# A change to a kernel

A Trainium2 kernel in raw Bass. Each change is traced through the code before it is run; then its result is given, and at the end why.

## The inputs

From the reference program:

~~~python
D_MODEL = 1024
BATCH = 1
SEQ = 256
DEPTH = 1
CTX_LEN = 256
GRID_W = 64
D_MIX = D_MODEL
RW_WIDTH = D_MIX // 2
RW_HEAD = 64
RW_HEADS = RW_WIDTH // RW_HEAD
DECAY_LORA = 64
AAA_LORA = 64
MLA_WIDTH = D_MIX - RW_WIDTH
MLA_HEADS = 8
QK_NOPE = 64
QK_ROPE = 32
QK_DIM = QK_NOPE + QK_ROPE
V_HEAD = MLA_WIDTH // MLA_HEADS
Q_LORA = 384
KV_LORA = 256
AXIS_DIM = QK_ROPE // 2
ROPE_THETA = 10000.0
Q_BLOCK = 128
NORM_EPS = 1e-6
LNX_EPS = 64e-5
ATTN_SCALE = QK_DIM ** -0.5
N_SHIFT = 3 * RW_WIDTH + 2 * DECAY_LORA + 2 * AAA_LORA
MLA_LAT = Q_LORA + KV_LORA + QK_ROPE
D_IN = N_SHIFT + RW_WIDTH + MLA_LAT + MLA_WIDTH
SPLITS = (N_SHIFT, N_SHIFT + RW_WIDTH, N_SHIFT + RW_WIDTH + MLA_LAT)
DEPTH_2 = 2
CHUNK = 64
N_META = 16
N_HEADS = 8
N_KV_HEADS = 2
HEAD_DIM = 128
KV_GROUP = N_HEADS // N_KV_HEADS
ATTN_WIDTH = N_HEADS * HEAD_DIM
IDX_HEADS = 8
IDX_DIM = 64
TOPK_MAX = 256
Q_BLOCK_2 = 64
RNN_WIDTH = D_MODEL
RNN_BLOCKS = 8
RNN_BLOCK_DIM = RNN_WIDTH // RNN_BLOCKS
def setup_inputs(seed=0):
    out = dict(first_inputs(seed))
    for name, value in second_inputs(seed + 1).items():
        if name != "x":
            out[name + "_2"] = value
    return out
def setup_inputs(seed=0):
    import zlib
    import numpy as np
    out = dict(_drawn_inputs(seed))
    spreads = {}
    factors = {'rw_w2': 7.85,
     'rw_a0': 3.393,
     'rw_kk': 3.256,
     'rw_ka': 3.158,
     'rw_lnx_g': 2.97,
     'rw_lnx_b': 4.525,
     'mla_q_norm_g': 8.0,
     'mla_kv_norm_g': 5.397,
     'mix_norm_g_2': 2.793,
     'q_norm_g_2': 8.0,
     'k_norm_g_2': 8.0,
     'rnn_ba_2': 8.0,
     'rnn_bx_2': 8.0,
     'conv_dw_b_2': 4.258,
     'conv_ln_g_2': 6.856,
     'conv_ln_b_2': 6.216,
     'ffn_norm_g_2': 4.344}
    for name, (base, spread) in spreads.items():
        noise = np.random.default_rng([zlib.crc32(name.encode()), seed]).standard_normal(out[name].shape)
        drawn = base * np.exp(spread * noise) if base else spread * noise
        out[name] = jnp.asarray(drawn.astype(out[name].dtype))
    for name, factor in factors.items():
        out[name] = (out[name] * factor).astype(out[name].dtype)
    return out
~~~

## The kernel

This version passes the check below. Parts that the changes do not touch are left out, as marked.

~~~python
from contextlib import ExitStack
import numpy as np
import concourse.bass as bass
from concourse import mybir
F32 = mybir.dt.float32
ALU = mybir.AluOpType
ACT = mybir.ActivationFunctionType
AX_X = mybir.AxisListType.X
P = 128
D = 1024
KD = D // P
TX = 256
T1 = 2 * TX
META = 16
T2 = TX + META
# ... lines 16 to 22 left out
IDX_SCALE = 512 ** -0.5
TOPK = 64
BIG = 1e30
TAKEN = -3e38
LAYERS = 2
FT = 22
RING = 4
SLOT = 2048
ARENA = 39168
ADA, WIN, UQ, UKV, WO1, R1 = 0, 12, 26, 28, 29, 33
# ... lines 33 to 42 stand in the diff
FIRST_QUERY = [META, META + 64, META + 192]
def key_tiles(t):
    return [(at, min(n, KEYS[t] - at)) for at, n in KT if at < KEYS[t]]
CONST0 = [("ident", 128), ("ones", 128)]
CONST1 = [("blk", 128), ("perm32", 32), ("mcos", TX), ("msin", TX), ("mask", 256),
          ("lev", 384), ("restart", T1)]
CONST2 = [("perm128", 128), ("perm64", 128), ("cosa", T2), ("sina", T2), ("cosi", T2), ("sini", T2),
          ("adm", 3 * T2)]
PARAM1 = [("norm_g", 8), ("ada_b", 24), ("c", 16), ("mu", 28), ("w0", 8), ("a0", 8), ("kk", 4), ("ka", 4),
          ("rk", 4), ("lnx_g", 4), ("lnx_b", 4), ("q_g", 3), ("kv_g", 2), ("final_g", 8)]
PARAM2 = [("mix_g", 8), ("q_g", 1), ("k_g", 1), ("conv_w", 32), ("conv_b", 8), ("ba", 8), ("bx", 8),
          ("lam", 8), ("dw_w", 248), ("dw_b", 8), ("ln_g", 8), ("ln_b", 8), ("ffn_g", 8)]
def total(spec):
    return sum(n for _, n in spec)
def place(spec, name):
    at = 0
# ... lines 59 to 67 left out
def build(nc, x_h, const0_h, const1_h, const2_h, param1_h, param2_h, meta_h, w1_h, w2_h, out_h):
    with ExitStack() as ctx:
# ... lines 70 to 73 left out
        PS = ctx.enter_context(nc.psum_tensor("PS", [P, 8, 512], F32))
        ring = sb("ring", [P, RING, SLOT])
# ... lines 76 to 81 left out
        arena = sb("arena", [P, ARENA])
# ... lines 83 to 88 left out
        def cut(base, *shape):
            n = int(np.prod(shape))
            assert base + n <= ARENA, (base, n)
            return shaped(arena[:, base:base + n], *shape)
# ... lines 93 to 96 left out
        def const(buffer, spec, name, *shape):
            at, n = place(spec, name)
            return shaped(buffer[:, at:at + n], *(shape or (n,)))
        ident, ones = const(c0, CONST0, "ident"), const(c0, CONST0, "ones")
# ... lines 101 to 122 left out
        SH = cut(8448, 14, T1)
# ... lines 124 to 143 left out
        ST, US, SP = cut(29952, 2, 2, 4, CH), cut(6912, 2, 4, CH), cut(7424, 2, 4, CH)
# ... lines 145 to 151 left out
        adm = const(cst, CONST2, "adm", 3, T2)
        q2 = [{n: const(par2[:, l, :], PARAM2, n) for n, _ in PARAM2} for l in range(LAYERS)]
        conv_w = [const(par2[:, l, :], PARAM2, "conv_w", KD, 4) for l in range(LAYERS)]
        dw_w = [const(par2[:, l, :], PARAM2, "dw_w", KD, 31) for l in range(LAYERS)]
        NT = cut(0, KD, T2)
        AT = cut(0, KD, T2)
        QIb = cut(2176, 4, T2)
        KIb = cut(3264, T2)
        Qb = cut(3536, KD, T2)
        Kb = cut(5712, 2, T2)
        Vb = cut(6256, 3, 256)
        XR = cut(7024, KD, T2 + 3)
        YG = cut(9224, KD, T2)
        CVA = cut(11400, KD, T2 + 30)
        CVG = cut(13816, KD, T2)
        GT = cut(15992, 24, T2)
        FA = cut(15992, FT, T2)
        ISC = cut(22520, 2, T2)
        BI = cut(23064, 2, T2)
        SB = cut(23608, 4, T2)
        PT = cut(24696, 3, 8, T2)
        U4, RG, IG = cut(31224, KD, T2), cut(33400, KD, T2), cut(35576, KD, T2)
        TQ = cut(37752, 4, T2)
# ... lines 175 to 180 stand in the diff
        SG = cut(22520, 2, T2)
        KSW = SG[:, 0, :]
        WI, M8 = small(0, 2, 8), small(16, 8)
        WT, VR = TQ[64:72, 3, :], SB[:, 0:2, :]
        NM, SM, RSM = small(24, 4), small(28, 4), small(32, 4)
        CF, NCF, L1, L2, L3, L4 = (small(40 + 8 * i, 8) for i in range(6))
        EPSB = small(96, 1)
        CSQ = cut(11400, KD, T2)
        consts_in, consts1_in, params_in, x_in = (
            sem("consts_in"), sem("consts1_in"), sem("params_in"), sem("x_in"))
        slot_in = [sem(f"slot_in{i}") for i in range(RING)]
# ... lines 192 to 226 left out
        def slot_wait(pe, n):
            pe.wait_ge(slot_in[n % RING], 16 * (n // RING + 1))
        def halves(h):
            return slice(64 * h, 64 * h + 64)
# ... lines 231 to 236 left out
        WIN_TILES = []
# ... lines 238 to 248 left out
        def keep_mla(act, j):
# ... lines 250 to 253 left out
            nc.scalar.activation(PTM[:, h % 2, :, P * t:P * t + P],
                                 PS[:, 6 + j % 2, :].rearrange("p (s q) -> p s q", s=4),
                                 ACT.Copy).then_inc(mpt_kept, 1)
# ... lines 257 to 266 left out
        def mla_out(dve, h):
            dve.wait_ge(mo_made, h + 1)
            o = REST[halves(h % 2), 7 + h // 2, :]
            nc.vector.tensor_tensor(o, o, PS[halves(h % 2), h % 2, 0:TX], ALU.mult).then_inc(mo_kept, 1)
        KSQ, RSK = cut(30136, 2, T2), cut(30680, 2, T2)
        consts2_in, params2_in, fm_ready, mix_in = sem("consts2_in"), sem("params2_in"), sem("fm_ready"), sem("mix_in")
        out_in = sem("out_in")
        LAYER_COUNTS = dict(
            made=END_M, kept=END_M, gained=2 * KD, gate_scaled=2, sq=2 * KD, sums=2, root=2, normed=2 * KD, wi_made=1, wi_kept=1, v_turned=3, v_kept=3, iswap=1, iswap2=1, iroped=2, logits=4,
            relu=4, relu_used=4, u4=1, lam_exp=1, lam_one=1, lam_ln=1, coef=1, decays=1, sq_in=1, b_root=1, rnn_over=1,
# ... lines 277 to 280 left out
        L = dict(zip(LAYER_COUNTS, zeroed))
        BASE = [{name: l * n + (SPENT[i] if i < len(SPENT) else 0) for i, (name, n) in enumerate(LAYER_COUNTS.items())}
# ... lines 283 to 287 left out
        def lslot_wait(pe, l, n):
            pe.wait_ge(slot_in[slot_of(l, n) % RING], 16 * (slot_of(l, n) // RING + 1))
        def first_token(l):
            return META if l == LAYERS - 1 else 0
        def rounds(l):
            return [(t, g) for t in range(3) for g in range(2) if t or l < LAYERS - 1]
        def slot_free(sp, n):
            if n < WIN:
                sp.wait_ge(tile_made, n + 1)
            elif n < UQ:
                sp.wait_ge(tile_made, WIN + 2 * (n - WIN) + 2)
            elif n < WO1:
                sp.wait_ge(mv_made, 4)
            elif n < R1:
                sp.wait_ge(x1_made, 2 * (n - WO1) + 2)
# ... lines 303 to 312 stand in the diff
                    sp.wait_ge(L["br_made"], B["br_made"] + 2 * (i - OR_S) + 2)
                elif FF_S <= i < DN_S:
                    sp.wait_ge(L["up_made"], B["up_made"] + 2 * ((i - FF_S) // 2) + 2)
                elif i >= DN_S:
                    sp.wait_ge(L["down_used"], B["down_used"] + i - DN_S + 1)
# ... lines 318 to 324 stand in the diff
            sp.wait_ge(out_in, 16 * KD // 2)
        def tensor_layers(pe, l):
            mm = nc.tensor.matmul
            B, NW = BASE[l], slice(0, T2)
            NQ = slice(first_token(l), T2)
            def sum_tiles(src, bank, n, done):
                for k in range(n):
                    last = mm(PS[:, bank, NQ], ones, src[:, k, NQ], start=k == 0, stop=k == n - 1)
                last.then_inc(done, 1)
            def norm_sums(nth, bank, nw):
                for k in range(KD):
                    pe.wait_ge(L["sq"], B["sq"] + KD * nth + k + 1)
                    last = mm(PS[:, bank, nw], ones, SQ2[:, k, nw], start=k == 0, stop=k == KD - 1)
                last.then_inc(L["sums"], 1)
            def project(n, m, nw):
                lslot_wait(pe, l, n)
                for f in range(2):
                    if m + f >= 4:
                        pe.wait_ge(L["kept"], B["kept"] + m + f - 3)
                    for k in range(KD):
                        last = mm(PS[:, (m + f) % 4, nw], lslot(l, n, KD, 256)[:, k, P * f:P * f + P], NT[:, k, nw],
                                  start=k == 0, stop=k == KD - 1)
                    last.then_inc(L["made"], 1)
# ... lines 348 to 350 left out
            for m in range(4):
                if m % 2 == 0:
                    lslot_wait(pe, l, QI_S + m // 2)
                for k in range(KD):
                    if m == 0:
                        pe.wait_ge(L["gained"], B["gained"] + k + 1)
                    last = mm(PS[:, m, NQ], lslot(l, QI_S + m // 2, KD, 256)[:, k, P * (m % 2):P * (m % 2) + P],
                              GH[:, k, NQ], start=k == 0, stop=k == KD - 1)
                last.then_inc(L["made"], 1)
                if m == 0 and l == 0:
                    pe.wait_ge(fn_sq, KD)
                    for k in range(KD):
                        last = mm(PS[:, 4, META:T2], ones, SQ1[:, k, 0:TX], start=k == 0, stop=k == KD - 1)
                    last.then_inc(fn_sums, 1)
                if m == 0:
                    norm_sums(0, 5, NW)
            lslot_wait(pe, l, KW_S)
            w = lslot(l, KW_S, KD, 256)
            pe.wait_ge(L["kept"], B["kept"] + KI_M - 3)
            for k in range(KD):
# ... lines 371 to 386 stand in the diff
                    pe.wait_ge(L["kept"], B["kept"] + V_M + 2)
                    for t, (at, n) in enumerate(KT):
                        for g in range(2):
                            last = nc.tensor.transpose(PS[0:n, 4 + t, P * g:P * g + P], VR[:, g, at:at + n], ident)
                        last.then_inc(L["v_turned"], 1)
                if i < 3:
                    if i:
                        pe.wait_ge(L["qk_read"], B["qk_read"] + i)
                    for j in range(4 if i < 2 else 2):
                        nw = NQ if i < 2 else NW
                        last = mm(PS[:, 4 + j, nw], ones, SQ2[:, 4 * i + j, nw] if i < 2 else KSQ[:, j, :],
# ... lines 398 to 418 stand in the diff
                m = GA_M + i
# ... lines 420 to 428 stand in the diff
                first, rows = QT[t]
                if r:
                    pe.wait_ge(L["pt_kept"], B["pt_kept"] + r)
                for j in range(4):
                    last = mm(PS[0:rows, 4 + j, 0:KEYS[t]], Qb[:, 4 * g + j, first:first + rows], Kb[:, g, 0:KEYS[t]],
                              start=True, stop=True)
                last.then_inc(L["scores"], 1)
                project(GT_S + each * r, GT_M + 2 * each * r, NQ)
                pe.wait_ge(L["prob"], B["prob"] + r + 1)
                for j in range(4):
                    for s, (at, n) in enumerate(key_tiles(t)):
                        last = nc.tensor.transpose(PS[0:n, 4 + j, P * s:P * s + rows], SB[0:rows, j, at:at + n],
                                                   ident[0:rows, 0:rows])
# ... lines 442 to 444 left out
            pe.wait_ge(L["pt_kept"], B["pt_kept"] + len(R))
# ... lines 446 to 457 left out
            pe.wait_ge(L["kept"], B["kept"] + END_M)
            pe.wait_ge(L["rnn_over"], B["rnn_over"] + 1)
# ... lines 460 to 510 left out
            for i in range(FT // 2):
                lslot_wait(pe, l, DN_S + i)
# ... lines 513 to 523 left out
        def scalar_layers(act, l):
            a = nc.scalar.activation
            B, NW, q2l = BASE[l], slice(0, T2), q2[l]
            Q0 = first_token(l)
            NQ = slice(Q0, T2)
            def keep(m, out, func, src=None, nw=NQ, **more):
                act.wait_ge(L["made"], B["made"] + m + 1)
                a(out, PS[:, m % 4, nw] if src is None else src, func, **more).then_inc(L["kept"], 1)
            def inverse_root(out, sums, n, done):
                a(out, sums, ACT.Ln, bias=EPSB, scale=1.0 / n)
                nc.scalar.drain()
                a(out, out, ACT.Exp, scale=-0.5).then_inc(done, 1)
            for k in range(KD if l else 0):
                act.wait_ge(L["h_added"], BASE[l - 1]["h_added"] + k + 1)
                a(GH[:, k, :], H[:, k, :], ACT.Identity, scale=q2l["mix_g"][:, k:k + 1]).then_inc(L["gained"], 1)
                a(SQ2[:, k, :], H[:, k, :], ACT.Square).then_inc(L["sq"], 1)
            a(L1, q2l["lam"], ACT.Abs)
            nc.scalar.drain()
            a(L1, L1, ACT.Exp, scale=-1.0).then_inc(L["lam_exp"], 1)
# ... lines 543 to 549 left out
            else:
                act.wait_ge(L["sums"], B["sums"] + 1)
                inverse_root(RS2[:, 0, :], PS[:, 5, NW], D, L["root"])
            for i in range(4):
                keep(QI_M + i, QIb[:, i, NQ], ACT.Copy)
            def swap_halves(out, src, n):
                for lo in range(0, src.shape[0], 2 * n):
                    a(out[lo:lo + n], src[lo + n:lo + 2 * n], ACT.Copy, scale=-1.0)
                    last = a(out[lo + n:lo + 2 * n], src[lo:lo + n], ACT.Copy)
                return last
            act.wait_ge(L["made"], B["made"] + KI_M + 1)
            a(WT, PS[64:72, KI_M % 4, NW], ACT.Copy)
            for h in range(2):
                last = a(KIb[halves(h), :], PS[0:64, KI_M % 4, NW], ACT.Copy)
# ... lines 564 to 576 stand in the diff
            act.wait_ge(L["normed"], B["normed"] + KD)
            a(KSQ, Kb, ACT.Square)
            a(SQ2[:, :, NQ], Qb[:, :, NQ], ACT.Square).then_inc(L["qk_sq"], 1)
            for i in range(2):
                keep(V_M + i, VR[:, i, :], ACT.Copy, nw=NW)
            for i in range(8):
                if i == 7:
                    for t, (_, rows) in enumerate(KT):
                        act.wait_ge(L["v_turned"], B["v_turned"] + t + 1)
                        a(Vb[0:rows, t, :], PS[0:rows, 4 + t, 0:256], ACT.Copy).then_inc(L["v_kept"], 1)
                keep(XR_M + i, XR[:, i, 3:], ACT.Copy, nw=NW)
                if i % 2 == 0 and i < 6:
                    b = i // 2
                    act.wait_ge(L["qk_sums"], B["qk_sums"] + b + 1)
                    if b == 0:
                        act.wait_ge(L["iroped"], B["iroped"] + 1)
                    a(RS2[:, 4 * b:4 * b + 4, NQ] if b < 2 else RSK, PS[:, 4:8, NQ] if b < 2 else PS[:, 4:6, NW],
                      ACT.Ln, bias=EPSB, scale=1.0 / P).then_inc(L["qk_read"], 1)
                if i == 4:
                    nc.scalar.drain()
# ... lines 597 to 646 stand in the diff
                             accum_out=SM[0:rows, j:j + 1])
                last.then_inc(L["exp"], 1)
                for i in range(2):
                    keep(GT_M + each * r + i, GT[:, each * r + i, NQ], ACT.Sigmoid)
                act.wait_ge(L["pt_made"], B["pt_made"] + r + 1)
                for j in range(4):
                    h = 4 * g + j
                    whole = sum(n == P for _, n in key_tiles(t))
                    if whole:
                        last = a(PT[:, 0:whole, h, first:first + rows],
                                 PS[:, 4 + j, 0:P * whole].rearrange("p (s q) -> p s q", q=P), ACT.Copy)
                    for s, (_, n) in enumerate(key_tiles(t)):
                        if n < P:
                            last = a(PT[0:n, s, h, first:first + rows], PS[0:n, 4 + j, P * s:P * s + rows], ACT.Copy)
# ... lines 661 to 663 left out
            for h in range(8):
                act.wait_ge(L["o_made"], B["o_made"] + h + 1)
                a(AT[:, h, NQ], PS[:, 4 + h % 4, NQ], ACT.Copy).then_inc(L["o_kept"], 1)
            act.wait_ge(L["conv_cent"], B["conv_cent"] + 1)
            a(CSQ[:, :, NQ], CVG[:, :, NQ], ACT.Square).then_inc(L["conv_sq"], 1)
# ... lines 669 to 671 left out
            for i in range(8):
                last = a(CVG[:, i, NQ], CVG[:, i, NQ], ACT.Silu, bias=q2l["ln_b"][:, i:i + 1],
                         scale=q2l["ln_g"][:, i:i + 1])
            last.then_inc(L["conv_out"], 1)
            for k in range(KD):
                act.wait_ge(L["br_kept"], B["br_kept"] + 25 + k)
                a(GH[:, k, NQ], H[:, k, NQ], ACT.Identity, scale=q2l["ffn_g"][:, k:k + 1]).then_inc(L["gained"], 1)
                a(SQ2[:, k, NQ], H[:, k, NQ], ACT.Square).then_inc(L["sq"], 1)
            act.wait_ge(L["sums"], B["sums"] + 2)
            inverse_root(RS2[:, 0, NQ], PS[:, 4, NQ], D, L["root"])
# ... lines 682 to 684 left out
                    a(SG[:, i, NQ], SG[:, i, NQ], ACT.Silu).then_inc(L["gate_kept"], 1)
                else:
                    act.wait_ge(L["gate_made"], B["gate_made"] + i + 1)
                    act.wait_ge(L["up_kept"], B["up_kept"] + i - 1)
                    a(SG[:, i % 2, NQ], PS[:, i % 2, NQ], ACT.Silu).then_inc(L["gate_kept"], 1)
        def vector_layers(dve, l):
            v = nc.vector
            tt, ts, stt = v.tensor_tensor, v.tensor_scalar, v.scalar_tensor_tensor
            dr = v.drain
# ... lines 694 to 717 stand in the diff
            dve.wait_ge(L["lam_ln"], B["lam_ln"] + 1)
            ts(L3, L3, -1.0, None, ALU.add)
            dr()
            ts(L4, L3, 0.0, None, ALU.is_equal)
            ts(L3, L3, 1e-30, None, ALU.max)
            dr()
            v.reciprocal(L3, L3)
            tt(L2, L2, L1, ALU.mult)
            tt(L4, L4, L1, ALU.mult)
# ... lines 727 to 729 left out
            tt(L2, L2, L4, ALU.add)
# ... lines 731 to 735 left out
            ts(CF, L2, 8.0, None, ALU.mult).then_inc(L["coef"], 1)
            if l == 0:
# ... lines 738 to 744 left out
                tt(MIX[:, META:T2], MIX[:, META:T2], RSF[:, META:T2], ALU.mult).then_inc(mix_in, 1)
# ... lines 746 to 749 left out
            for k in range(KD):
                tt(NT[:, k, :], GH[:, k, :], RS2[:, 0, :], ALU.mult).then_inc(L["normed"], 1)
            tt(COSR, cosi, RS2[:, 0, :], ALU.mult)
            tt(SINR, sini, RS2[:, 0, :], ALU.mult)
            v.memset(CVA[:, :, 0:30], 0.0)
            v.memset(XR[:, :, 0:3], 0.0)
            dr()
            dve.wait_ge(L["iswap"], B["iswap"] + 1)
            tt(RL[:, :, NQ], RL[:, :, NQ], over(SINR[:, NQ], 4), ALU.mult)
            tt(QIb[:, :, NQ], QIb[:, :, NQ], over(COSR[:, NQ], 4), ALU.mult)
            dr()
            tt(QIb[:, :, NQ], QIb[:, :, NQ], RL[:, :, NQ], ALU.add).then_inc(L["iroped"], 1)
            dve.wait_ge(L["iswap2"], B["iswap2"] + 1)
            tt(KSW, KSW, sini, ALU.mult)
            tt(KIb, KIb, cosi, ALU.mult)
            dr()
# ... lines 766 to 777 stand in the diff
                nw = NQ if b < 2 else NW
                to = Qb[:, 4 * b:4 * b + 4, NQ] if b < 2 else Kb
                tt(TQ[:, 0:n, nw], TQ[:, 0:n, nw], over(sina[:, nw], n), ALU.mult)
                tt(to, to, over(cosa[:, nw], n), ALU.mult)
                dr()
                tt(to, to, TQ[:, 0:n, nw], ALU.add).then_inc(L["swap_used"], 1)
                for c in range(8):
                    last = stt(U4[:, c, :], XR[:, c, b + 1:b + 1 + T2], conv_w[l][:, c, b + 1:b + 2], U4[:, c, :],
                               ALU.mult, ALU.add)
# ... lines 787 to 835 stand in the diff
                bias = adm[0:rows, 0, 0:nk] if t == 0 else BI[:, t - 1, 0:nk]
                dve.wait_ge(L["scores"], B["scores"] + r + 1)
                if r:
                    dve.wait_ge(L["pt_made"], B["pt_made"] + r)
                s = SB[0:rows, :, 0:nk]
# ... lines 841 to 853 stand in the diff
            v = nc.vector
            tt, stt = v.tensor_tensor, v.scalar_tensor_tensor
            dr = v.drain
            B, q2l = BASE[l], q2[l]
            NQ = slice(first_token(l), T2)
            for i in range(32):
                b, f = divmod(i, 8)
                if i == 4:
                    dve.wait_ge(L["conv_sum"], B["conv_sum"] + 1)
                    stt(CVG[:, :, NQ], over(PS[:, 4, NQ], 8), -1.0 / D, CVG[:, :, NQ], ALU.mult, ALU.add
                        ).then_inc(L["conv_cent"], 1)
                if i == 9:
                    dve.wait_ge(L["conv_root"], B["conv_root"] + 1)
                    tt(CVG[:, :, NQ], CVG[:, :, NQ], over(TQ[:, 0, NQ], 8), ALU.mult).then_inc(L["conv_normed"], 1)
# ... lines 868 to 878 left out
                else:
                    tt(H[:, f, NQ], H[:, f, NQ], made, ALU.add).then_inc(L["br_kept"], 1)
            dr()
            dve.wait_ge(L["root"], B["root"] + 2)
            for i in range(FT):
                if i < 2:
                    dve.wait_ge(L["gate_made"], B["gate_made"] + i + 1)
                    tt(SG[:, i, NQ], PS[:, i, NQ], RS2[:, 0, NQ], ALU.mult).then_inc(L["gate_scaled"], 1)
                if i == 0:
                    for k in range(KD):
                        tt(NT[:, k, NQ], GH[:, k, NQ], RS2[:, 0, NQ], ALU.mult).then_inc(L["normed"], 1)
# ... lines 890 to 895 left out
            for f in range(KD):
                dve.wait_ge(L["down_made"], B["down_made"] + f + 1)
                tt(H[:, f, NQ], H[:, f, NQ], PS[:, f, NQ], ALU.add).then_inc(L["h_added"], 1)
# ... lines 899 to 920 left out
        def chunk_exps(act, n, d, bank):
# ... lines 922 to 926 left out
            nc.scalar.activation(EX[:, d], sums[:, :, 1, :], ACT.Exp, scale=DECAY).then_inc(S["exps_made"], 1)
# ... lines 928 to 935 left out
        def tensor_scan(pe):
            mm = nc.tensor.matmul
            each = [(q, h) for q in range(4) for h in range(2)]
# ... lines 939 to 1088 left out
        def scalar_scan(act):
# ... lines 1090 to 1092 left out
            def keep_first(n, d):
# ... lines 1094 to 1097 left out
                a(AS[:, d], q4(PS[:, 4 * d + 3, 0:256]), ACT.Copy).then_inc(S["a_kept"], 1)
            for d in range(2):
                keep_first(0, d)
            for n in range(NCH + 1):
                m = n - 1
                for l in range(1, 6):
                    for d in range(2):
                        if n < NCH:
                            S = SCAN[d]
                            act.wait_ge(S["p_made"], 5 * n + l)
                            a(P1[:, d], q4(PS[:, 4 * d, 0:256]), ACT.Copy).then_inc(S["p_kept"], 1)
                    if l == 1 and n < NCH:
                        for d in range(2):
# ... lines 1111 to 1114 left out
                            a(BKN[:, n % 2, d], q4(PS[:, 4 * d + 2, :]), ACT.Copy).then_inc(S["t_kept"], 1)
                    if l == 1 and m >= 0:
                        for d in range(2):
                            S = SCAN[d]
                            act.wait_ge(S["rh_made"] if m else S["v_made"], m if m else 1)
                            a(RH[:, d], q4(PS[:, 4 * d + 3, 0:256]), ACT.Copy).then_inc(S["rh_kept"], 1)
                    if l == 2 and m >= 0:
                        for d in range(2):
                            S = SCAN[d]
                            act.wait_ge(S["u_made"], m + 1)
                            a(US[:, d], q4(PS[:, 4 * d + 2, 0:256]), ACT.Copy).then_inc(S["u_kept"], 1)
# ... lines 1126 to 1128 left out
                    if l == 4 and m >= 4:
                        for d in range(2):
                            S, c = SCAN[d], chunk_at(d, m)
                            act.wait_ge(S["y_made"], m - 3)
                            a(YF[:, d, :, heads(c - 4)], q4(PS[:, 4 * d + 3, 0:256]), ACT.Copy).then_inc(S["y_kept"], 1)
# ... lines 1134 to 1153 left out
        def vector_scan(dve):
# ... lines 1155 to 1160 left out
            def first_inverse(n, d):
# ... lines 1162 to 1169 left out
                tt(zw, zw, over(eye, 8), ALU.add).then_inc(S["z_ready"], 1)
# ... lines 1171 to 1180 left out
            def widened(n, l, d):
# ... lines 1182 to 1185 left out
                tt(zw, zw, PS[:, 4 * d + 1, 0:256 * k], ALU.add).then_inc(S["z_ready"] if l < 5 else S["zf_ready"], 1)
# ... lines 1187 to 1190 left out
            def state(m, d):
# ... lines 1192 to 1195 left out
                for q in range(4):
                    made, end, to = PS[:, 4 * d + 3, heads(4 + q)], PC[:, d, q, c:c + 1], ST[:, (m + 1) % 2, d, q, :]
# ... lines 1198 to 1226 left out
        def _(sp):
            sp.dma_start(par[:, 0:total(PARAM1)], param1_h).then_inc(params_in, 16)
            sp.dma_start(c0[:, :], const0_h).then_inc(consts_in, 16)
            for n in range(R1):
                if n >= RING:
                    slot_free(sp, n - RING)
                if n == WO1:
                    sp.wait_ge(steps_over, 4)
                sp.dma_start(ring[:, n % RING, :], w1_h[STREAM[n]]).then_inc(slot_in[n % RING], 16)
                if n == WIN + 1:
                    sp.dma_start(low, w1_h[LORA, :, 0:1024]).then_inc(lora_in, 16)
                if n == 1:
                    sp.dma_start(XT, x_h).then_inc(x_in, 16)
                if n == RING - 1:
                    sp.dma_start(cst[:, 0:total(CONST1)], const1_h).then_inc(consts1_in, 16)
                    sp.dma_start(H[:, :, 0:META], meta_h).then_inc(consts2_in, 16)
                    for l in range(LAYERS):
                        sp.dma_start(par2[:, l, :], param2_h[l]).then_inc(params2_in, 16)
            sp.wait_ge(pn_var, 1)
            sp.dma_start(cst[:, 0:total(CONST2)], const2_h).then_inc(consts2_in, 16)
            sync_layers(sp)
        @block.tensor
        def _(pe):
# ... lines 1250 to 1285 left out
            for n in range(WIN, UQ):
# ... lines 1287 to 1320 left out
                for f in range(2):
                    rows, width, dst, _ = WIN_TILES[m - WIN]
                    pe.wait_ge(tile_kept, m - 3)
                    lo = T1 - width
# ... lines 1325 to 1427 left out
        def _(act):
            a = nc.scalar.activation
            def inverse_root(out, sums, n, e, done):
# ... lines 1431 to 1433 left out
                if done is not None:
                    last.then_inc(done, 1)
            act.wait_ge(params_in, 16)
            a(SC[:, :, :], c_in.rearrange("p (k c) -> p k c", c=2), ACT.Sigmoid).then_inc(c_sig, 1)
            for n in range(12):
                act.wait_ge(tile_made, n + 1)
                a(ROWS[0:2, 256 * n:256 * n + 256], PS[0:2, n % 4, 0:256], ACT.Copy).then_inc(tile_kept, 1)
# ... lines 1441 to 1461 left out
            for i, (rows, width, dst, func) in enumerate(WIN_TILES):
# ... lines 1463 to 1479 left out
                if i == 10:
# ... lines 1481 to 1483 left out
                    a(KSS, KSS, ACT.Exp, scale=-0.5).then_inc(kk_root, 1)
# ... lines 1485 to 1491 left out
                if i == 25:
# ... lines 1493 to 1495 left out
                    a(MT1[:, 0, 0:TX], MT1[:, 0, 0:TX], ACT.Exp, scale=-0.5).then_inc(lat_root, 1)
            for h in range(8):
                act.wait_ge(mq_made, h + 1)
                a(QM[0:96, h, :], PS[0:96, h % 4, 0:TX], ACT.Copy).then_inc(mq_kept, 1)
            for h in range(8):
                act.wait_ge(mk_made, h + 1)
                a(KM[0:64, h, :], PS[0:64, h % 4, :], ACT.Copy).then_inc(mk_kept, 1)
            for t in range(4):
                act.wait_ge(mv_made, t + 1)
                a(VM[:, t, :], PS[:, t, :], ACT.Copy).then_inc(mv_kept, 1)
            for i in range(NCH // 2):
                act.wait_ge(vt_made, i + 1)
                a(VT[:, 2 * i:2 * i + 2].rearrange("p n c i -> p (n c i)"), PS[:, 4 + i, :], ACT.Copy).then_inc(vt_kept, 1)
# ... lines 1509 to 1525 left out
            for k in range(KD):
                act.wait_ge(x1_kept, k + 1)
                a(GH[:, k, META:T2], XT[:, k, TX:T1], ACT.Identity, scale=FM[:, k:k + 1]).then_inc(L["gained"], 1)
                a(SQ1[:, k, 0:TX], XT[:, k, TX:T1], ACT.Square).then_inc(fn_sq, 1)
                a(SQ2[:, k, META:T2], XT[:, k, TX:T1], ACT.Square, scale=final_g[:, k:k + 1]).then_inc(L["sq"], 1)
# ... lines 1531 to 1533 left out
        def _(pool):
# ... lines 1535 to 1565 left out
        def _(dve):
            v = nc.vector
            tt, ts, stt = v.tensor_tensor, v.tensor_scalar, v.scalar_tensor_tensor
# ... lines 1569 to 1600 left out
            for j, i in enumerate(SHIFT_ORDER):
# ... lines 1602 to 1604 left out
                for e in range(2):
                    dr()
                    to = SH[:, i, :].rearrange("p (b t) -> p b t", b=2)[:, :, 1 - e:TX - e]
# ... lines 1608 to 1616 left out
                if j == 10:
                    dve.wait_ge(kk_sums, 1)
                    ts(KSS, PS[:, 4:8, :], 1e-24, None, ALU.max).then_inc(kk_var, 1)
# ... lines 1620 to 1651 left out
            for i in range(17):
                if i < 16:
# ... lines 1654 to 1656 left out
                    ts(MNEG[:, i:i + 1], MNEG[:, i:i + 1], -MLA_SCALE, None, ALU.mult).then_inc(ms_max, 1)
                if i >= 1:
# ... lines 1659 to 1662 left out
                    ts(PM[:, j % 4, :], PM[:, j % 4, :], MRS[:, j:j + 1], None, ALU.mult).then_inc(mp_ready, 1)
# ... lines 1664 to 1675 left out
            tt(y, y, sq, ALU.add).then_inc(pn_in, 1)
# ... lines 1677 to 1696 left out
            tt(GH[:, :, 0:META], H[:, :, 0:META], along(q2[0]["mix_g"], META), ALU.mult).then_inc(fm_ready, 1)
            for i in range(8):
                dve.wait_ge(x1_made, i + 1)
                stt(XT[:, i, TX:T1], PS[:, i % 4, 0:TX], MOD[:, 16 + i, 0:1], XT[:, i, TX:T1],
                    ALU.mult, ALU.add).then_inc(x1_kept, 1)
            for l in range(LAYERS):
                vector_layers(dve, l)
def layout_constants():
    i = np.arange(P)
    r64 = i % 64
    def swap(width):
        m = np.zeros((P, P), np.float32)
        half = width // 2
        for o in range(P):
            first = o % width < half
# ... lines 1712 to 1765 left out
def layout_layer(v, l):
# ... lines 1767 to 1775 left out
    at = np.cumsum([0, 1024, 256, 256, 512, 64, 8, 1024, 1024, 2048, 3072])
# ... lines 1777 to 1810 left out
~~~

## The check

Each version is built for the chip and then run in the instruction-level simulator with its race detector on. The run must end, and the outputs must be finite and agree with the reference within bounds. A version can fail by a data race, a semaphore race, a deadlock, NaN or inf, wrong values, a read of memory that it has not written, or a refusal by the build. The simulator fills memory that was never written with NaN and refuses most reads of bytes that still belong to an earlier tile.

## Change 1, to the kernel above

~~~diff
--- before.py
+++ after.py
@@ -33,10 +33,11 @@
 STREAM = [*range(12), 18, 14, 15, 12, 13, 16, 17, *range(19, 26), *range(27, 34)]
 LORA, N1 = 26, 34
 SHIFT_ORDER = (12, 13, 4, 5, 6, 7, 0, 1, 2, 3, 8, 9, 10, 11)
-(QI_S, KW_S, Q_S, K_S, V_S, XR_S, CV_S, GA_S, YG_S, GT_S, OR_S, OA_S, OC_S, WO_S, FF_S, DN_S, N2) = (
-    0, 2, 3, 7, 8, 9, 13, 21, 22, 26, 38, 42, 46, 50, 54, 76, 87)
-QI_M, KI_M, Q_M, K_M, V_M, XR_M, CV_M, GA_M, YG_M, GT_M, END_M = (
-    0, 4, 5, 13, 15, 17, 25, 41, 57, 65, 89)
+(QI_S, KW_S, CV_S, Q_S, K_S, V_S, XR_S, YG_S, GA_S, GT_S, OR_S, OA_S, OC_S, WO_S, FF_S, DN_S, N2) = (
+    0, 2, 3, 11, 15, 16, 17, 21, 25, 26, 38, 42, 46, 50, 54, 76, 87)
+LSTREAM = [*range(3), *range(13, 21), *range(3, 13), *range(22, 26), 21, *range(26, 87)]
+QI_M, KI_M, CV_M, Q_M, K_M, V_M, XR_M, YG_M, GA_M, GT_M, END_M = (
+    0, 4, 5, 21, 29, 31, 33, 41, 49, 65, 89)
 QT = [(0, META), (META, P), (META + P, P)]
 KT = [(0, P), (P, P), (2 * P, T2 - 2 * P)]
 KEYS = [META, META + P, T2]
@@ -175,6 +176,7 @@
         SQ2, RS2 = cut(24696, KD, T2), cut(26872, KD, T2)
         RL = cut(29048, 4, T2)
         GH = U4
+        DEC = cut(7024, KD, T2)
         RSF, MIX, COSR, SINR = (RS2[:, i, :] for i in range(1, 5))
         MG = RG
         MTB = IG
@@ -303,10 +305,10 @@
             else:
                 l, i = divmod(n - R1, N2)
                 B = BASE[l]
-                for first, last, tile in ((QI_S, KW_S, QI_M), (Q_S, V_S, Q_M), (XR_S, GA_S, XR_M), (YG_S, OR_S, YG_M)):
+                for first, last, tile in ((QI_S, KW_S, QI_M), (CV_S, GA_S, CV_M), (GT_S, OR_S, GT_M)):
                     if first <= i < last:
                         sp.wait_ge(L["made"], B["made"] + tile + 2 * (i - first) + 2)
-                for one, tile in ((KW_S, Q_M), (V_S, XR_M), (GA_S, YG_M)):
+                for one, tile in ((KW_S, CV_M), (GA_S, GT_M)):
                     if i == one:
                         sp.wait_ge(L["made"], B["made"] + tile)
                 if OR_S <= i < FF_S:
@@ -318,7 +320,7 @@
         def sync_layers(sp):
             for n in range(R1, R1 + LAYERS * N2):
                 slot_free(sp, n - RING)
-                sp.dma_start(ring[:, n % RING, :], w2_h[(n - R1) // N2, (n - R1) % N2]).then_inc(slot_in[n % RING], 16)
+                sp.dma_start(ring[:, n % RING, :], w2_h[(n - R1) // N2, LSTREAM[(n - R1) % N2]]).then_inc(slot_in[n % RING], 16)
             for f in range(0, KD, 2):
                 sp.wait_ge(L["h_added"], BASE[LAYERS - 1]["h_added"] + f + 2)
                 sp.dma_start(out_h[:, f:f + 2, :], H[:, f:f + 2, META:T2]).then_inc(out_in, 16)
@@ -371,16 +373,32 @@
                 pe.wait_ge(L["normed"], B["normed"] + k + 1)
                 last = mm(PS[0:72, KI_M % 4, NW], w[:, k, 0:72], NT[:, k, :], start=k == 0, stop=k == KD - 1)
             last.then_inc(L["made"], 1)
+            for i in range(8):
+                if i == 1:
+                    for t in range(2):
+                        last = nc.tensor.transpose(PS[:, 4, 8 * t:8 * t + 8], WT[:, META + P * t:META + P * t + P],
+                                                   ident[64:72, 64:72])
+                    last.then_inc(L["wi_made"], 1)
+                if 2 <= i < 6:
+                    t, g = divmod(i - 2, 2)
+                    nk = slice(0, KEYS[t + 1])
+                    if i == 2:
+                        pe.wait_ge(L["wi_kept"], B["wi_kept"] + 1)
+                        pe.wait_ge(L["iroped"], B["iroped"] + 2)
+                    else:
+                        pe.wait_ge(L["relu"], B["relu"] + i - 2)
+                    for j in range(4):
+                        h = 4 * g + j
+                        last = mm(PS[:, 4 + j, nk], QIb[halves(h % 2), h // 2, META + P * t:META + P * t + P],
+                                  KIb[halves(h % 2), nk], start=True, stop=True)
+                    last.then_inc(L["logits"], 1)
+                project(CV_S + i, CV_M + 2 * i, NW)
             for i in range(4):
                 project(Q_S + i, Q_M + 2 * i, NQ)
-            for t in range(2):
-                last = nc.tensor.transpose(PS[:, 4, 8 * t:8 * t + 8], WT[:, META + P * t:META + P * t + P],
-                                           ident[64:72, 64:72])
-            last.then_inc(L["wi_made"], 1)
             project(K_S, K_M, NW)
             project(V_S, V_M, NW)
             pe.wait_ge(L["qk_sq"], B["qk_sq"] + 1)
-            pe.wait_ge(L["wi_kept"], B["wi_kept"] + 1)
+            pe.wait_ge(L["relu"], B["relu"] + 4)
             for i in range(4):
                 if i == 3:
                     pe.wait_ge(L["qk_read"], B["qk_read"] + 3)
@@ -398,21 +416,8 @@
                                   start=True, stop=True)
                     last.then_inc(L["qk_sums"], 1)
                 project(XR_S + i, XR_M + 2 * i, NW)
-            for i in range(8):
-                if 3 <= i < 7:
-                    t, g = divmod(i - 3, 2)
-                    nk = slice(0, KEYS[t + 1])
-                    if i == 3:
-                        pe.wait_ge(L["v_kept"], B["v_kept"] + 3)
-                        pe.wait_ge(L["iroped"], B["iroped"] + 2)
-                    else:
-                        pe.wait_ge(L["relu"], B["relu"] + i - 3)
-                    for j in range(4):
-                        h = 4 * g + j
-                        last = mm(PS[:, 4 + j, nk], QIb[halves(h % 2), h // 2, META + P * t:META + P * t + P],
-                                  KIb[halves(h % 2), nk], start=True, stop=True)
-                    last.then_inc(L["logits"], 1)
-                project(CV_S + i, CV_M + 2 * i, NW)
+            for i in range(4):
+                project(YG_S + i, YG_M + 2 * i, NQ)
             lslot_wait(pe, l, GA_S)
             pe.wait_ge(L["u4"], B["u4"] + 1)
             for i in range(16):
@@ -420,9 +425,8 @@
                 pe.wait_ge(L["kept"], B["kept"] + m - 3)
                 last = mm(PS[:, m % 4, NW], lslot(l, GA_S, 16, P)[:, i, :], U4[:, i % 8, :], start=True, stop=True)
                 last.then_inc(L["made"], 1)
-            for i in range(4):
-                project(YG_S + i, YG_M + 2 * i, NQ)
-            pe.wait_ge(L["relu"], B["relu"] + 4)
+            pe.wait_ge(L["v_kept"], B["v_kept"] + 3)
+            pe.wait_ge(L["swap_used"], B["swap_used"] + 3)
             R = rounds(l)
             each = 12 // len(R)
             for r, (t, g) in enumerate(R):
@@ -564,13 +568,26 @@
             last.then_inc(L["kept"], 1)
             nc.scalar.drain()
             swap_halves(RL[:, :, NQ], QIb[:, :, NQ], 32).then_inc(L["iswap"], 1)
-            for i in range(4):
+            swap_halves(KSW, KIb, 32).then_inc(L["iswap2"], 1)
+            for i in range(8):
+                if i == 1:
+                    act.wait_ge(L["wi_made"], B["wi_made"] + 1)
+                    a(WI.rearrange("p t h -> p (t h)"), PS[:, 4, 0:16], ACT.Copy).then_inc(L["wi_kept"], 1)
+                if 2 <= i < 6:
+                    nk = slice(0, KEYS[(i - 2) // 2 + 1])
+                    act.wait_ge(L["logits"], B["logits"] + i - 1)
+                    if i > 2:
+                        act.wait_ge(L["relu_used"], B["relu_used"] + i - 2)
+                    a(RL[:, :, nk], PS[:, 4:8, nk], ACT.Relu).then_inc(L["relu"], 1)
+                for f in range(2):
+                    m = CV_M + 2 * i + f
+                    c = 2 * (i // 2) + f
+                    if i % 2 == 0:
+                        keep(m, CVA[:, c, 30:], ACT.Copy, nw=NW)
+                    else:
+                        keep(m, CVG[:, c, :], ACT.Sigmoid, nw=NW)
+            for i in range(8):
                 keep(Q_M + i, Qb[:, i, NQ], ACT.Copy)
-            swap_halves(KSW, KIb, 32).then_inc(L["iswap2"], 1)
-            for i in range(4, 8):
-                keep(Q_M + i, Qb[:, i, NQ], ACT.Copy)
-            act.wait_ge(L["wi_made"], B["wi_made"] + 1)
-            a(WI.rearrange("p t h -> p (t h)"), PS[:, 4, 0:16], ACT.Copy).then_inc(L["wi_kept"], 1)
             for i in range(2):
                 keep(K_M + i, Kb[:, i, :], ACT.Copy, nw=NW)
             nc.scalar.drain()
@@ -597,50 +614,36 @@
                     a(RS2[:, :, NQ], RS2[:, :, NQ], ACT.Exp, scale=-0.5)
                     a(RSK, RSK, ACT.Exp, scale=-0.5).then_inc(L["qk_root"], 1)
             for i in range(8):
-                if i < 3:
-                    if i:
-                        act.wait_ge(L["swap_used"], B["swap_used"] + i)
+                if i in (0, 2, 4):
+                    b = i // 2
+                    if b:
+                        act.wait_ge(L["swap_used"], B["swap_used"] + b)
                     else:
                         act.wait_ge(L["qk_normed"], B["qk_normed"] + 1)
-                    if i < 2:
-                        last = swap_halves(TQ[:, :, NQ], Qb[:, 4 * i:4 * i + 4, NQ], 64)
+                    if b < 2:
+                        last = swap_halves(TQ[:, :, NQ], Qb[:, 4 * b:4 * b + 4, NQ], 64)
                     else:
                         last = swap_halves(TQ[:, 0:2, :], Kb, 64)
                     last.then_inc(L["swapped"], 1)
-                if 3 <= i < 7:
-                    nk = slice(0, KEYS[(i - 3) // 2 + 1])
-                    act.wait_ge(L["logits"], B["logits"] + i - 2)
-                    if i > 3:
-                        act.wait_ge(L["relu_used"], B["relu_used"] + i - 3)
-                    a(RL[:, :, nk], PS[:, 4:8, nk], ACT.Relu).then_inc(L["relu"], 1)
-                for f in range(2):
-                    m = CV_M + 2 * i + f
-                    c = 2 * (i // 2) + f
-                    if i % 2 == 0:
-                        keep(m, CVA[:, c, 30:], ACT.Copy, nw=NW)
-                    else:
-                        keep(m, CVG[:, c, :], ACT.Sigmoid, nw=NW)
+                keep(YG_M + i, YG[:, i, NQ], ACT.Gelu_apprx_tanh)
             for i in range(8):
                 keep(GA_M + i, RG[:, i, :], ACT.Sigmoid, nw=NW, bias=q2l["ba"][:, i:i + 1])
             for i in range(8):
                 keep(GA_M + 8 + i, IG[:, i, :], ACT.Sigmoid, nw=NW, bias=q2l["bx"][:, i:i + 1])
-            act.wait_ge(L["qk_sums"], B["qk_sums"] + 3)
             act.wait_ge(L["coef"], B["coef"] + 1)
             nc.scalar.drain()
             for i in range(8):
-                a(SQ2[:, i, :], RG[:, i, :], ACT.Exp, scale=NCF[:, i:i + 1])
+                a(DEC[:, i, :], RG[:, i, :], ACT.Exp, scale=NCF[:, i:i + 1])
             for i in range(8):
                 last = a(RG[:, i, :], RG[:, i, :], ACT.Tanh, scale=CF[:, i:i + 1])
             last.then_inc(L["decays"], 1)
-            for i in range(8):
-                keep(YG_M + i, YG[:, i, NQ], ACT.Gelu_apprx_tanh)
-                if i == 3:
-                    act.wait_ge(L["sq_in"], B["sq_in"] + 1)
-                    a(U4, U4, ACT.Sqrt).then_inc(L["b_root"], 1)
             R = rounds(l)
             each = 2 * (12 // len(R))
             for r, (t, g) in enumerate(R):
                 first, rows = QT[t]
+                if r == len(R) // 3:
+                    act.wait_ge(L["sq_in"], B["sq_in"] + 1)
+                    a(U4, U4, ACT.Sqrt).then_inc(L["b_root"], 1)
                 act.wait_ge(L["max"], B["max"] + r + 1)
                 for j in range(4):
                     last = a(SB[0:rows, j, 0:KEYS[t]], SB[0:rows, j, 0:KEYS[t]], ACT.Exp, bias=NM[0:rows, j:j + 1],
@@ -694,24 +697,23 @@
             B, NW, q2l = BASE[l], slice(0, T2), q2[l]
             Q0 = first_token(l)
             NQ = slice(Q0, T2)
-            def conv_start(c):
-                dve.wait_ge(L["kept"], B["kept"] + CV_M + 4 * (c // 2) + 2 + c % 2 + 1)
-                tt(CVA[:, c, 30:], CVA[:, c, 30:], CVG[:, c, :], ALU.mult)
-                dr()
-                ts(CVG[:, c, NQ], CVA[:, c, Q0:T2], dw_w[l][:, c, 0:1], q2l["dw_b"][:, c:c + 1], ALU.mult, ALU.add)
-                dr()
-            def conv_taps(c, lo, hi):
-                for j in range(lo, hi):
-                    stt(CVG[:, c, NQ], CVA[:, c, j + Q0:j + T2], dw_w[l][:, c, j:j + 1], CVG[:, c, NQ],
-                        ALU.mult, ALU.add)
-                    dr()
             def conv_work(lo, hi):
                 for n in range(lo, hi):
-                    c, j = 2 + n // 31, n % 31
+                    p, j = divmod(n, 31)
+                    pair = (2 * p, 2 * p + 1)
                     if j == 0:
-                        conv_start(c)
+                        dve.wait_ge(L["kept"], B["kept"] + CV_M + 4 * p + 4)
+                        cva = CVA[:, 2 * p:2 * p + 2, 30:]
+                        tt(cva, cva, CVG[:, 2 * p:2 * p + 2, :], ALU.mult)
+                        dr()
+                        for c in pair:
+                            ts(CVG[:, c, NQ], CVA[:, c, Q0:T2], dw_w[l][:, c, 0:1], q2l["dw_b"][:, c:c + 1],
+                               ALU.mult, ALU.add)
                     else:
-                        conv_taps(c, j, j + 1)
+                        for c in pair:
+                            stt(CVG[:, c, NQ], CVA[:, c, j + Q0:j + T2], dw_w[l][:, c, j:j + 1], CVG[:, c, NQ],
+                                ALU.mult, ALU.add)
+                    dr()
             dve.wait_ge(L["lam_exp"], B["lam_exp"] + 1)
             ts(L3, L1, 1.0, None, ALU.add)
             dve.drain().then_inc(L["lam_one"], 1)
@@ -766,12 +768,43 @@
             tt(KIb, KIb, KSW, ALU.add).then_inc(L["iroped"], 1)
             dve.wait_ge(L["wi_kept"], B["wi_kept"] + 1)
             ts(WI, WI, IDX_SCALE, None, ALU.mult)
-            dve.wait_ge(L["qk_root"], B["qk_root"] + 1)
-            stt(Qb[:, :, NQ], Qb[:, :, NQ], q2l["q_g"], RS2[:, :, NQ], ALU.mult, ALU.mult)
-            stt(Kb, Kb, q2l["k_g"], RSK, ALU.mult, ALU.mult).then_inc(L["qk_normed"], 1)
+            dr()
+            v.tensor_copy(ISC, adm[:, 1:3, :])
+            dr()
+            done = 0
+            for i in range(4):
+                t, g = divmod(i, 2)
+                nk = slice(0, KEYS[t + 1])
+                dve.wait_ge(L["relu"], B["relu"] + i + 1)
+                for j in range(4):
+                    h = 4 * g + j
+                    last = stt(ISC[:, t, nk], RL[:, j, nk], WI[:, t, h:h + 1], ISC[:, t, nk], ALU.mult, ALU.add)
+                    if j < 3:
+                        dr()
+                last.then_inc(L["relu_used"], 1)
+                dr()
+                if g:
+                    for _ in range(TOPK // 8):
+                        v.max(M8, ISC[:, t, nk])
+                        dr()
+                        v.match_replace(ISC[:, t, nk], M8, ISC[:, t, nk], TAKEN)
+                        dr()
+                    ts(BI[:, t, nk], ISC[:, t, nk], TAKEN / 2, -BIG, ALU.is_gt, ALU.mult)
+                else:
+                    conv_work(done, done + 5)
+                    done += 5
+            conv_work(done, 58)
+            def normalise():
+                dve.wait_ge(L["qk_root"], B["qk_root"] + 1)
+                stt(Qb[:, :, NQ], Qb[:, :, NQ], q2l["q_g"], RS2[:, :, NQ], ALU.mult, ALU.mult)
+                stt(Kb, Kb, q2l["k_g"], RSK, ALU.mult, ALU.mult).then_inc(L["qk_normed"], 1)
             for c in range(8):
                 dve.wait_ge(L["kept"], B["kept"] + XR_M + c + 1)
                 ts(U4[:, c, :], XR[:, c, 0:T2], conv_w[l][:, c, 0:1], q2l["conv_b"][:, c:c + 1], ALU.mult, ALU.add)
+                if c < 5:
+                    conv_work(58 + 2 * c, 60 + 2 * c)
+                if c == 5:
+                    normalise()
             for b in range(3):
                 dve.wait_ge(L["swapped"], B["swapped"] + b + 1)
                 n = 4 if b < 2 else 2
@@ -787,49 +820,27 @@
                 if b < 2:
                     dr()
             last.then_inc(L["u4"], 1)
-            v.tensor_copy(ISC, adm[:, 1:3, :])
             v.memset(PT[:, 1, :, FIRST_QUERY[1]:META + P], 0.0)
-            dr()
-            for i in range(4):
-                t, g = divmod(i, 2)
-                nk = slice(0, KEYS[t + 1])
-                dve.wait_ge(L["relu"], B["relu"] + i + 1)
-                for j in range(4):
-                    h = 4 * g + j
-                    last = stt(ISC[:, t, nk], RL[:, j, nk], WI[:, t, h:h + 1], ISC[:, t, nk], ALU.mult, ALU.add)
-                    if j < 3:
-                        dr()
-                last.then_inc(L["relu_used"], 1)
+            def rnn_inputs():
+                dve.wait_ge(L["decays"], B["decays"] + 1)
+                tt(IG, IG, U4, ALU.mult)
                 dr()
-                if i < 3:
-                    if i % 2 == 0:
-                        conv_start(i // 2)
-                    conv_taps(i // 2, 16 if i == 1 else 1, 31 if i == 1 else 16)
-            for t in range(2):
-                nk = slice(0, KEYS[t + 1])
-                for _ in range(TOPK // 8):
-                    v.max(M8, ISC[:, t, nk])
+                tt(U4, DEC, DEC, ALU.mult)
+                dr()
+                stt(U4, U4, 1.0, RG, ALU.add, ALU.mult).then_inc(L["sq_in"], 1)
+            def rnn_scan(lo, hi):
+                if lo == 0:
+                    dve.wait_ge(L["b_root"], B["b_root"] + 1)
+                    tt(IG, IG, U4, ALU.mult)
                     dr()
-                    v.match_replace(ISC[:, t, nk], M8, ISC[:, t, nk], TAKEN)
+                for c in range(lo, hi):
+                    v.tensor_tensor_scan(U4[:, c, :], DEC[:, c, :], IG[:, c, :], 0.0, ALU.mult, ALU.add)
+                if hi == KD:
                     dr()
-                ts(BI[:, t, nk], ISC[:, t, nk], TAKEN / 2, -BIG, ALU.is_gt, ALU.mult)
-            conv_taps(1, 16, 31)
-            dve.wait_ge(L["decays"], B["decays"] + 1)
-            tt(IG, IG, U4, ALU.mult)
-            dr()
-            tt(U4, SQ2, SQ2, ALU.mult)
-            dr()
-            stt(U4, U4, 1.0, RG, ALU.add, ALU.mult).then_inc(L["sq_in"], 1)
-            dve.wait_ge(L["b_root"], B["b_root"] + 1)
-            tt(IG, IG, U4, ALU.mult)
-            dr()
-            for c in range(8):
-                v.tensor_tensor_scan(U4[:, c, :], SQ2[:, c, :], IG[:, c, :], 0.0, ALU.mult, ALU.add)
-            dr()
-            dve.wait_ge(L["kept"], B["kept"] + YG_M + 8)
-            tt(YG[:, :, NQ], YG[:, :, NQ], U4[:, :, NQ], ALU.mult).then_inc(L["rnn_over"], 1)
+                    tt(YG[:, :, NQ], YG[:, :, NQ], U4[:, :, NQ], ALU.mult).then_inc(L["rnn_over"], 1)
             R = rounds(l)
-            each = 156 // len(R)
+            conv_until = (68, 90, 94, 96, 98, 98, 106, 124) if len(R) == 6 else (68, 90, 100, 102, 104, 124)
+            conv_work(*conv_until[0:2])
             for r, (t, g) in enumerate(R):
                 first, rows = QT[t]
                 nk = KEYS[t]
@@ -841,13 +852,22 @@
                 stt(s, PS[0:rows, 4:8, 0:nk], ATT_SCALE, over(bias, 4), ALU.mult, ALU.add)
                 dr()
                 v.tensor_reduce(NM[0:rows], s, axis=AX_X, op=ALU.max, negate=True).then_inc(L["max"], 1)
-                conv_work(each * r, each * r + 4)
+                at, to = conv_until[r + 1:r + 3]
+                conv_work(at, min(at + 2, to))
                 dve.wait_ge(L["exp"], B["exp"] + r + 1)
                 v.reciprocal(RSM[0:rows], SM[0:rows])
                 dr()
                 tt(s, s, along(RSM[0:rows], nk), ALU.mult).then_inc(L["prob"], 1)
-                conv_work(each * r + 4, each * r + each)
-            conv_work(156, 31 * 6)
+                conv_work(min(at + 2, to), to)
+                if len(R) == 6:
+                    if r == 1:
+                        rnn_inputs()
+                    elif r in (2, 3):
+                        rnn_scan(4 * (r - 2), 4 * (r - 1))
+                elif r == 0:
+                    rnn_inputs()
+                elif r in (1, 2):
+                    rnn_scan(4 * (r - 1), 4 * r)
             dve.sem_inc(L["conv_sum_in"], 1)
             vector_branches(dve, l)
         def vector_branches(dve, l):
~~~

### Trace

1. The diff, hunk by hunk.
- Constants: CV moves ahead of Q. The `_M` values become QI 0, KI 4, CV 5, Q 21, K 29, V 31, XR 33, YG 41, GA 49, GT 65. `LSTREAM` remaps the weight tiles.
- `DEC = cut(7024, KD, T2)`, over XR.
- `slot_free`: ranges over the `made` semaphore. `sync_layers`: the DMA source index.
- Tensor queue: the eight CV projects, the WI transposes (bank 4) and the logits (banks 4-7) come straight after KI. YG goes before GA. The waits for `relu` 4 and `v_kept` 3 move, and `swap_used` 3 is a new wait.
- Scalar queue: `iswap2`, WI copy, relu and CV keeps move forward. The swaps sit among the YG keeps. Decays go to DEC, the `qk_sums` 3 wait goes, and Sqrt sits in the rounds.
- Vector queue: conv runs in channel pairs, ISC and top-k move forward, normalise follows c == 5, and the rnn work moves into the rounds.

2. Do the weight tiles agree? `LSTREAM` is 0-2, 13-20, 3-12, 22-25, 21, 26-86, with lengths 3+8+10+4+1+61 = 87 = N2. Positions 3-10 give the old CV 13-20, positions 11-20 the old Q, K, V and XR 3-12, positions 21-24 the old YG, and position 25 the old GA 21. They match.

3. Does `slot_free` wait for the right counts? Position 3 waits 5+2 = 7, which covers CV tiles m = 5, 6. Position 10 waits 21, position 16 waits 5+26+2 = 33, position 24 waits 49. KW waits `made` 5, GA waits 65, and position 26 waits 67. The tensor queue uses positions in ascending order, so each count covers that slot's readers.

4. Is the order of `made` and `kept` one and the same? Tensor order: QI 0-3, KI 4, CV 5-20, Q 21-28, K 29-30, V 31-32, XR 33-40, YG 41-48, GA 49-64, GT 65-88. The scalar keeps run in the same order, one increment each, and the total stays 89.

5. The moved WI transposes. They read `WT[:, META + P * t:...]`, where `WT` is `TQ[64:72, 3, :]`. The writer is the scalar queue: after `act.wait_ge(L["made"], B["made"] + KI_M + 1)` comes `a(WT, PS[64:72, KI_M % 4, NW], ACT.Copy)`, and then the two KIb copies, the second of which increments `kept`. With the four QI keeps before it, `kept` reaches B+5 only after the WT copy; B+4 precedes it.

6. What has the tensor queue waited for before it reads WT? Before KI: `kept` ≥ B+KI_M-3 = B+1, and `normed` up to B+8 inside KI. At i = 0, `project(CV_S, 5, NW)` waits `kept` ≥ B+5+0-3 = B+2 and then, for f = 1, B+3. At i = 1 the transposes are issued with no wait of their own. Only afterwards does `project(CV_S + 1, 7, NW)` wait B+4 and B+5. At the transposes the highest `kept` waited for is therefore B+3, two short of the increment that covers WT.

7. Does some other chain order it? `normed` is incremented by the vector queue after `root`, which the scalar queue gives before the QI keeps, so it says nothing of WT. `lslot_wait` for position 3 rests on a DMA that waits on tiles of the preceding stream; none of its printed waits follows the WT copy. Position 4's load waits `made` 2, a tensor count. Finishing KI's matmuls lets the scalar queue begin the WT copy, but that is the opposite direction. The engines have independent instruction streams that only semaphores order, as the Trainium skill's architecture overview states. The 16 CV matmuls between KI and the transposes make a delay, not an order.

8. What closed it before? The removed block stood after all four Q projects. The last had m = 11, f = 1 and waited `kept` ≥ B+12-3 = B+9, beyond B+5. The move dropped that implied wait. The read of TQ[64:72, 3, :] and the scalar write to it are unordered in both layers.

9. Do the bank 4 writes also conflict? The `norm_sums` reader is on bank 5. The scalar read of bank 5 precedes QI keeps, and `kept` ≥ B+1 covers it. The reader of the layer-0 bank 4 sums lies in left-out lines and is not judged. The logits wait `wi_kept` 1 before overwriting bank 4, and `relu` counts 1-3 guard their later rounds. Q/K sums wait `relu` 4.

10. The relu chain: does it stall? Tensor i = 2 waits `iroped` 2, which needs `iswap` and `iswap2`; both are issued before the CV keeps. Scalar i = 3 waits `relu_used` 1. The vector queue needs `wi_kept` and `relu` 1, both given earlier. `conv_work(0, 5)` waits `kept` CV_M+4 = 9, given by scalar i = 0 and 1. `conv_work(10, 58)` reaches n = 31 and needs 13, given by i = 2 and 3. No cycle appears there.

11. ISC shares bytes with KSW (both start at 22520). The copy into ISC comes after the KIb add and a `dr()`, so the last KSW read is done. RL is rewritten by Relu only after `logits`, itself behind `iroped` 2, which covers the vector reads of RL.

12. DEC (7024-9200) over XR (7024-9224): are the last XR reads finished? The GA matmuls wait `u4`, given after the last conv tap, and the scalar queue waits `made` for GA before writing DEC. The next layer's pad is memset again. The dropped `qk_sums` wait protected SQ2, which the decays no longer write.

13. The rounds: with six rounds, Sqrt stands at r = 2 and `sq_in` comes from `rnn_inputs` after r = 1. With four rounds, Sqrt stands at r = 1 and the inputs come after r = 0. `conv_until` ends at 124 = 4·31 in both cases, with 8 and 6 entries for indices up to 7 and 5. `normalise` waits `qk_root`, given at scalar XR i = 4, before the XR keeps that c = 6 and 7 need; that closes too.

14. Weighing: slot counts, remapped tiles, DEC and the pair convolution hold. The unordered one is step 6: the tensor queue reads WT having waited `kept` B+3 where B+5 is needed. The missing order holds on every schedule, since it is a property of the waits. Stale or wrong index weights would be a later consequence, and a race detector meets the unordered pair first. The forecast is a data race on `WT`, between the scalar copy and the PE transposes, already in layer 0.

Verdict before the run: it fails with a data race (chance of passing: 4 in 100).

### Result

The version failed with a data race.

~~~text
RaceCondition: Single-core race (core 0)
READ(arena) without proper synchronization with prior op WRITE(arena) which is Activation instruction #372, but this READ is only synchronized with Activation instructions through #370.
Prior Instruction I-9476 : ACT Activation wait:S[zeroed0]>=13 out=[dt.float32@arena_set+2545320:[[39168, 8], [1, 272]]] in=[dt.float32@PS_set+262144:[[4096, 8], [1, 272]], 0, 1, 0] func=ActivationFunctionType.Copy 
Current Instruction I-5108 :  PE Matmult out=[dt.float32@PS_set+2048:[[4096, 128], [1, 8]]] in=[dt.float32@c0_set+16448:[[256, 8], [1, 8]], dt.float32@arena_set+2545336:[[39168, 8], [1, 128]]] start_tensor_calc=True stop_tensor_calc=True is_transpose=True tile_size=(32, 128) tile_position=(64, 0) 
~~~

## Trying a fix

Step 6 found it: #372 is the `WT` copy, and #370 is the third QI keep, covered by `kept` B+3. A repair must make the moved transposes wait for B+`KI_M`+1, whose increment follows that copy; a wait directly before them keeps the reordering.

~~~diff
--- before.py
+++ after.py
@@ -376,4 +376,5 @@
             for i in range(8):
                 if i == 1:
+                    pe.wait_ge(L["kept"], B["kept"] + KI_M + 1)
                     for t in range(2):
                         last = nc.tensor.transpose(PS[:, 4, 8 * t:8 * t + 8], WT[:, META + P * t:META + P * t + P],
~~~

Count B+5 is given by the second KIb copy, behind the `WT` copy in the scalar queue. Those copies need only the KI matmuls, already issued, so no cycle arises, and `project(CV_S + 1, ...)` demands the same count shortly after. No count or space changes. The remaining risk is a second fault hidden behind the first, among the moved convolution and rnn work or in left-out lines; the printed waits there appear to close. Chance of passing: 85 in 100.

The patched version passed the check.

The pass confirms that the one added wait cures the race, and the run showed no hidden second fault; the patched version was not run on a chip. The transposes now wait for the two KIb copies too, since the `WT` copy has no increment of its own; a count given by that copy itself would also have ordered them, so the "must" above is too strong. `project(CV_S + 1, ...)` waits for the same count anyway.

## Why change 1 failed

Engines run in parallel and synchronise only through semaphores, by the Trainium skill's architecture overview, so a reader needs a wait on a count given at or after its writer. Before the change the Q projects' waits for `kept` supplied that order by position alone. A chip is exposed too: the matmuls in between guarantee no order, and a stale `WT` would give wrong index weights (not run).

The trace in hindsight. The forecast was right, and step 6 decided it; the pass with that one wait added bears it out. Step 8's B+9 for the old place recounts correctly. Its "in both layers" follows from the waits, but the failing run stopped at the first pair. Step 9 left open the reader of the layer-0 sums in bank 4, whose lines are left out. The patched version's pass settles that doubt, and the slot, DEC and round checks of steps 3, 12 and 13, for the simulator only.

To carry over. When a block is moved earlier on one engine's queue, recompute what that queue's waits order at the new place, chains through other engines included, and compare it with the writer of each operand and the earlier uses of each output; waits inside neighbouring calls may have been its only protection.
